# A change to a kernel

A Trainium2 kernel in raw Bass. Each change is traced through the code before it is run; then its result is given, and at the end why.

## The inputs

From the reference program:

~~~python
D_MODEL = 1024
BATCH = 1
SEQ = 512
DEPTH = 1
HEAD_DIM = 64
A_HEADS = 8
A_Q_RANK = 256
A_V_LATENT = 128
IDX_HEADS = 8
IDX_DIM = 64
B_HEADS = 8
D_FF = 2816
MAX_TOPK = 256
Q_BLOCK = 128
ROPE_THETA = 10000.0
EPS = 1e-6
A_WIDTH = A_HEADS * HEAD_DIM
B_WIDTH = B_HEADS * HEAD_DIM
IN_SPLITS = (A_Q_RANK, HEAD_DIM, A_V_LATENT, IDX_DIM, IDX_HEADS,
             B_WIDTH, B_WIDTH, B_WIDTH, D_MODEL, D_MODEL)
IN_COLS = sum(IN_SPLITS)
RET_HEADS = 8
RET_DK = 64
RET_DV = 128
DN_HEADS = 8
DN_DK = 128
DN_DV = 128
CHUNK = 128
SHORT_CONV = 4
FFN_CONV = 3
ROPE_BASE = 10000.0
GN_EPS = 1e-5
RET_QK = RET_HEADS * RET_DK
RET_V = RET_HEADS * RET_DV
DN_QK = DN_HEADS * DN_DK
DN_V = DN_HEADS * DN_DV
SPLITS = (RET_QK, RET_QK, RET_V, RET_V, DN_QK, DN_QK, DN_V, DN_V, DN_HEADS, DN_HEADS, D_MODEL, D_MODEL)
D_IN = sum(SPLITS)
DN_CONV_CH = 2 * DN_QK + DN_V
_drawn_inputs = setup_inputs
def setup_inputs(seed=0):
    out = dict(first_inputs(seed))
    for name, value in second_inputs(seed + 1).items():
        if name != "x":
            out[name + "_2"] = value
    return out
def setup_inputs(seed=0):
    import zlib
    import numpy as np
    out = dict(_drawn_inputs(seed))
    spreads = {}
    factors = {'g_ffn1': 3.939,
     'g_mix': 3.41,
     'g_cq': 6.108,
     'g_q_a': 8.0,
     'g_k_a': 8.0,
     'g_ffn2': 5.961,
     'ret_norm_g_2': 31.368,
     'dn_norm_g_2': 34.552,
     'ffn_conv_b_2': 64.0,
     'g_mix_2': 4.381,
     'g_ffn_2': 8.0}
    for name, (base, spread) in spreads.items():
        noise = np.random.default_rng([zlib.crc32(name.encode()), seed]).standard_normal(out[name].shape)
        drawn = base * np.exp(spread * noise) if base else spread * noise
        out[name] = __import__('jax').numpy.asarray(drawn.astype(out[name].dtype))
    for name, factor in factors.items():
        out[name] = (out[name] * factor).astype(out[name].dtype)
    return out
~~~

## The kernel

This version passes the check below. Parts that the changes do not touch are left out, as marked.

~~~python
import functools
import itertools
import math
import numpy as np
import concourse.bass as bass
from concourse import mybir
F32 = mybir.dt.float32
F32R = mybir.dt.float32r
I32 = mybir.dt.int32
ALU = mybir.AluOpType
ACT = mybir.ActivationFunctionType
AX = mybir.AxisListType
P = 128
T = 512
NT = T // P
D = 1024
# ... lines 17 to 22 left out
GN_EPS = 1e-5
# ... lines 24 to 32 left out
def two_blocks_kernel(nc, A, out):
    LINE = 256
    sb_next = [16640]
    def at(name, shape, dt=F32, offset=None):
# ... lines 37 to 50 left out
    work = at("work", [P, 4096])
# ... lines 52 to 60 left out
    stat = at("stat", [P, 64])
# ... lines 62 to 65 left out
    PS = nc.alloc_psum_tensor("PS", [P, 8, 512], F32)
# ... lines 67 to 87 left out
    def dve_link(ins):
        count["d"] += 1
        ins.then_inc(dve_step, 1)
        nc.vector.wait_ge(dve_step, count["d"])
# ... lines 92 to 95 left out
    def pool_link(ins):
        count["p"] += 1
        ins.then_inc(pool_step, 1)
        nc.gpsimd.wait_ge(pool_step, count["p"])
# ... lines 100 to 140 left out
    def rounds(act, u, n, size=2048):
        for j in range(u, u + n):
            round_unit(act, j, j % 2, j // 2, size)
    def lo_unit(pool, u, slot, size=2048):
        pool.wait_ge(w_hi, u + 1)
        for c in range(0, size, 1024):
            part = slice(c, c + 1024)
# ... lines 148 to 156 left out
    def unit_T(pe, u, slot, bank, k0, nk, mh, ml, first, last, ready=None, asides={}):
        pe.wait_ge(w_lo, u + 1)
        W, L = (x[:, slot, 0:nk * 512].rearrange("p (k c) -> p k c", k=nk) for x in (wh, wl))
        for k in range(nk):
            if ready:
                pe.wait_ge(ready[0], ready[1] + k0 + k + 1)
# ... lines 163 to 169 left out
    def unit_N(pe, u, bank, k0, nk, sh, sl, first, last, ready=None, free=None, asides={}):
        pe.wait_ge(w_lo, u + 1)
        W, L = (x[:, u % 2, 0:nk * 512].rearrange("p (k c) -> p k c", k=nk) for x in (wh, wl))
        for k in range(nk):
            if ready:
                pe.wait_ge(ready[0], ready[1] + k0 + k + 1)
# ... lines 176 to 218 left out
    def start_pool(pool):
# ... lines 220 to 227 left out
        pool.affine_select(out=ident[:, :], in_=ident[:, :], compare_op=ALU.not_equal, fill=1.0, base=0,
                           pattern=[[-1, P]], channel_multiplier=1).then_inc(consts_set, 1)
# ... lines 230 to 294 left out
    def norm_act(act, n, g, u, cols):
# ... lines 296 to 298 left out
        for k in range(KD):
            act.wait_ge(x_ready, KD * n + k + 1)
            act.activation(h_hi[:, k, :], xT[:, k, :], ACT.Copy, scale=gain(g, k)).then_inc(hi_ready, 1)
# ... lines 302 to 312 left out
        act.activation(rstd, PS[:, 7, :], ACT.Sqrt, bias=eps_c, scale=1.0 / D).then_inc(sd_ready, 1)
# ... lines 314 to 324 left out
    def norm_dve(dve, n, g, cols):
        sq, acc, rstd = nscr[n][:, 0:2, :], nscr[n][:, 2, :], nscr[n][:, 3, :]
        for k in range(1, KD):
# ... lines 328 to 330 left out
            dve.tensor_tensor(acc, sq[:, 0, :] if k == 1 else acc, sq[:, k % 2, :], ALU.add).then_inc(sq_used, 1)
# ... lines 332 to 470 left out
    def taps(dve, j):
# ... lines 472 to 483 left out
        for m, c in tiles:
            ins = dve.scalar_tensor_tensor(taps_out[:, m, 2:T], taps_in[:, m, 0:T - 2], col(2, c),
                                           taps_out[:, m, 2:T], ALU.mult, ALU.add)
# ... lines 487 to 500 left out
    def down_act(act, stage, steps, before=None):
# ... lines 502 to 552 left out
    def residual(dve, stage, order, steps, scale, m):
# ... lines 554 to 557 left out
        dve.scalar_tensor_tensor(xT[:, m, :], PS[:, m, :], scale, xT[:, m, :], ALU.mult, ALU.add).then_inc(x_ready, 1)
    def down_dve(dve, stage, order, steps, scale, g):
        for m in range(KD + 4):
            if m < KD:
                residual(dve, stage, order, steps, scale, m)
# ... lines 563 to 565 left out
    PER = 64
# ... lines 567 to 587 left out
    sig_b = work[:, :].rearrange("p (a b) -> p a b", a=KD)
# ... lines 589 to 591 left out
    r1, r2 = work[:, 0:1024], work[:, 1024:2048]
    rot = work[:, 2048:4096]
    off = [0, 512, 1024, 896]
    wid = [512, 384, 256, 128]
    SPAN = 1280
    stick = work[:, 0:3 * SPAN].rearrange("p (a b) -> p a b", a=3)
# ... lines 598 to 602 left out
    b_z, b_ln, b_sp, b_spm, b_acc, b_exp, b_am, b_pv, b_hi, b_lo = (
        sem("b_" + s) for s in "z ln sp spm acc exp am pv hi lo".split())
    a_dot, a_relu, a_causal, a_lg, a_lgm, a_exp, a_pr, a_pT, a_pTev, lat_T, wv_mm, a_o, a_yhi, a_ylo = (
        sem("a_" + s) for s in "dot relu causal lg lgm exp pr pT pTev latT wv o yhi ylo".split())
# ... lines 607 to 613 left out
    def bcast_h(table, heads):
        return table.unsqueeze(2).to_broadcast([P, NT, heads, 32])
    def rotate(link, src, dst, heads, cs, sn):
# ... lines 617 to 627 left out
        return v.tensor_tensor(dst[:, :, :, 32:64], a, b, ALU.add)
# ... lines 629 to 652 left out
    def fill(pe, n):
        for _ in range(n):
# ... lines 655 to 678 left out
            at_k = slice(k * cols + c * P, k * cols + (c + 1) * P)
# ... lines 680 to 744 left out
    def mid1_pool(pool):
        pool.wait_ge(x_ready, KD * 2)
        pool.memset(negone[:, :], -1.0)
        pool_link(pool.memset(lower[:, :], 0.0))
        pool.affine_select(out=negtri[:, :], in_=negone[:, :], compare_op=ALU.is_ge, fill=0.0, base=0,
                           pattern=[[-1, P]], channel_multiplier=1)
        pool.affine_select(out=lower[:, :], in_=lower[:, :], compare_op=ALU.is_ge, fill=NEG, base=0,
                           pattern=[[-1, P]], channel_multiplier=1).then_inc(m1_consts, 1)
# ... lines 753 to 762 left out
        pool.tensor_tensor(qbT[:, :, :], qbT[:, :, :], nscr[1][:, 3, :].unsqueeze(1).to_broadcast([P, 4, T]), ALU.mult).then_inc(qb_set, 1)
        los(pool, um, 1)
        for i in range(1, NT):
            pool.wait_ge(a_rused, 8 * i)
            d = score[:, soff[i] + i * P:soff[i + 1]]
            pool.affine_select(out=d, in_=d, compare_op=ALU.is_ge, fill=NEG, base=0,
                               pattern=[[-1, P]], channel_multiplier=1).then_inc(a_causal, 1)
# ... lines 770 to 779 left out
    def earlier_keys(pool, h):
        for j in range(NT):
            d = stick[:, h % 3, off[j]:off[j] + P]
            ins = pool.affine_select(out=d, in_=d, compare_op=ALU.is_gt, fill=0.0, base=0,
                                     pattern=[[1, P]], channel_multiplier=-1)
        return ins
    wiT = work[:, 3072:3584]
    wi_T = sem("wi_turned")
    wi_g, fold_i = stack(Y_B + 8192, ("wi_g", [P, KD, 32], F32), ("fold_i", [P, 32], F32))
    def fold_gain(pool, wg, fold, w, n, g):
        pool.memset(wg[:, :, n:32], 0.0)
        pool_link(pool.tensor_tensor(fold[:, :], ident[:, 0:32], ident[:, 32:64], ALU.add))
        for c in (64, 96):
            pool_link(pool.tensor_tensor(fold[:, :], fold[:, :], ident[:, c:c + 32], ALU.add))
        return pool.tensor_tensor(wg[:, :, 0:n], w[:, :, :], vecs[:, 0, g:g + KD].unsqueeze(2).to_broadcast([P, KD, n]), ALU.mult)
    def narrow_product(wg, bank):
        for k in range(KD):
            j = 32 * (k % 4)
            ins = nc.tensor.matmul(PS[j:j + 32, bank, :], wg[:, k, :], xT[:, k, :], start=k < 4, stop=k >= 4, skip_group_check=True)
# ... lines 799 to 803 left out
    def mid1_pe(pe):
# ... lines 805 to 842 left out
        turn_q(pe, rot).then_inc(qi_T, 1)
# ... lines 844 to 867 left out
    def index_pe(pe):
        n = 0
        for i in range(1, NT):
            for h in range(8):
                r = PER * (h % 2)
                if n >= 3:
                    pe.wait_ge(a_relu, n - 2)
                nc.tensor.matmul(PS[:, dot_bank(n), 0:(i + 1) * P], qiT[r:r + PER, h // 2, i * P:(i + 1) * P],
                                 kiT[r:r + PER, 0:(i + 1) * P], start=True, stop=True).then_inc(a_dot, 1)
                if n % 2 and 5 <= n <= 19:
                    fill(pe, 1)
# ... lines 879 to 896 left out
    def index_dve(dve):
        n = 0
        for i in range(1, NT):
            s = score[:, soff[i]:soff[i + 1]]
            for h in range(8):
# ... lines 902 to 905 left out
                else:
                    dve.wait_ge(a_rused, n)
                    ins = dve.scalar_tensor_tensor(s, lgi[:, n % 2, 0:(i + 1) * P], w, s, ALU.mult, ALU.add)
                ins.then_inc(a_rused, 1)
                n += 1
    def topk_round(dve, n):
# ... lines 912 to 917 left out
        if (n + 1) % (TOPK // 8) == 0:
            dve_link(dve.tensor_scalar(drop[:, soff[i]:soff[i + 1]], s, -1e38, NEG, ALU.is_ge, ALU.mult))
    def scores_of(h):
        b = 3 * (h % 2)
        return PS[:, b:b + 3, :].rearrange("p a c -> p (a c)")[:, 0:SPAN]
    def pair_scores(pe, p, left, right, done):
        for j in range(NT):
            for h in (2 * p, 2 * p + 1):
                r = PER * (h % 2)
                ins = nc.tensor.matmul(scores_of(h)[:, off[j]:off[j] + wid[j]], left[r:r + PER, p, j * P:(j + 1) * P],
                                       right[r:r + PER, p, j * P:T], start=j < NT - 1, stop=False, skip_group_check=True)
        ins.then_inc(done, 1)
    def stick_pe(pe):
        fill(pe, AHEAD)
# ... lines 932 to 934 left out
        for p in range(4):
# ... lines 936 to 938 left out
            fill(pe, STICK[0])
            if p:
                stick_out(pe, p - 1)
            fill(pe, STICK[1])
            for h in (2 * p, 2 * p + 1):
                z = scores_of(h)
                pe.wait_ge(b_spm, h + 1)
                for j in range(NT):
                    for i in range(j, NT):
                        c = off[j] + (i - j) * P
                        ins = nc.tensor.matmul(z[:, c:c + wid[i]], negtri[:, :] if i == j else negone[:, :],
                                               stick[:, h % 3, off[i]:off[i] + wid[i]], start=False, stop=i == NT - 1,
                                               skip_group_check=True)
                ins.then_inc(b_acc, 1)
                fill(pe, STICK[2 + h % 2])
        fill(pe, LATE)
        stick_out(pe, 3)
    def stick_out(pe, p):
# ... lines 957 to 959 left out
        for j in range(NT):
            for h in (2 * p, 2 * p + 1):
                r = PER * (h % 2)
                ins = nc.tensor.matmul(PS[r:r + PER, 6, j * P:T], vb[:, j, h * PER:(h + 1) * PER],
                                       stick[:, h % 3, off[j]:off[j] + wid[j]], start=j == 0, stop=j == NT - 1,
                                       skip_group_check=True)
        ins.then_inc(b_pv, 1)
    def stick_act(act):
        rounds(act, um + 1, 1)
        for p in range(4):
            act.wait_ge(b_z, p + 1)
            for h in (2 * p, 2 * p + 1):
# ... lines 972 to 974 left out
                act_link(act.activation(e, scores_of(h), ACT.Abs))
                act_link(act.activation(e, e, ACT.Exp, scale=-1.0))
                act.activation(e, e, ACT.Ln, bias=one_c).then_inc(b_ln, 1)
            for h in (2 * p, 2 * p + 1):
                act.wait_ge(b_acc, h + 1)
                act.activation(stick[:, h % 3, :], scores_of(h), ACT.Exp).then_inc(b_exp, 1)
# ... lines 981 to 989 left out
    def stick_dve(dve):
        share = 3 * (TOPK // 8) // 4
        late = 3
        def softplus(h):
            e = stick[:, h % 3, :]
            dve.wait_ge(b_ln, h + 1)
            dve.scalar_tensor_tensor(e, scores_of(h), 0.0, e, ALU.max, ALU.add).then_inc(b_sp, 1)
# ... lines 997 to 1011 left out
    def sparse_pe(pe):
        pe.wait_ge(b_exp, 8)
        for g in range(GS + LAG + 3):
            if g < GS:
                if g % 2 == 0:
# ... lines 1017 to 1019 left out
                    for h in (g % 8, g % 8 + 1):
                        r = PER * (h % 2)
                        nc.tensor.matmul(PS[:, h % 2, 0:S], qaT[r:r + PER, h // 2, i * P:(i + 1) * P],
                                         kaT[r:r + PER, 0:S], start=True, stop=True).then_inc(a_lgm, 1)
            fill(pe, SPARSE[g])
            n = g - LAG
            if n >= 4 and n % 4 == 0:
# ... lines 1027 to 1030 left out
                for pair in range(2):
                    for j in range(tiles_seen):
                        for h in (2 * pair, 2 * pair + 1):
                            r, v = PER * (h % 2), (4 * (quad % 2) + h) * PER
                            ins = nc.tensor.matmul(PS[r:r + 64, 6, pair * P:(pair + 1) * P], pn[:, j, v:v + PER],
                                                   pT[:, j, h * P:(h + 1) * P], start=j == 0, stop=j == tiles_seen - 1,
                                                   skip_group_check=True)
# ... lines 1038 to 1044 left out
    def quad_of_y(y, quad):
        i, pair = quad // 2, 2 * (quad % 2)
        return y[:, pair:pair + 2, i * P:(i + 1) * P]
    def sparse_act(act):
        for g in range(GS + LAG + 3):
            if g < GS:
# ... lines 1051 to 1054 left out
                act.activation(pr[:, g % 3, 0:S], lg[:, g % 2, 0:S], ACT.Exp, bias=rstat[:, 32 + g % 2:33 + g % 2],
# ... lines 1056 to 1070 left out
    def sparse_dve(dve):
        for g in range(GS + LAG + 3):
# ... lines 1073 to 1080 left out
            if g < GS:
# ... lines 1082 to 1087 left out
                dve_link(dve.tensor_tensor_reduce(out=lg[:, g % 2, 0:S], in0=PS[:, g % 2, 0:S], in1=chosen, scale=1.0,
                                                  scalar=TAKEN, op0=ALU.add, op1=ALU.max, accum_out=rstat[:, 52 + g % 2:53 + g % 2]))
# ... lines 1090 to 1104 left out
    kd = work[:, 2048:3072].rearrange("p (t c) -> p t c", t=NT)
    def mid1_act(act):
# ... lines 1107 to 1113 left out
        for t in range(NT):
            ins = act.activation(pn[:, t, :], PS[:, t, :], ACT.Copy, scale=rcol[:, t:t + 1])
        ins.then_inc(m1_act, 1)
        act.wait_ge(m1_sd, 1)
        act.activation(stat[:, 0:8], stat[:, 0:8], ACT.Sqrt).then_inc(m1_sd, 1)
# ... lines 1119 to 1122 left out
        for k in range(2):
            ins = act.activation(cq_hi[:, k, :], PS[:, k, :], ACT.Copy, scale=gain(G_CQ, k))
# ... lines 1125 to 1128 left out
        for m in range(4):
            act.activation(qbT[:, m, :], PS[:, 4 + m, :], ACT.Copy, scale=PER ** -0.5).then_inc(m1_act, 1)
# ... lines 1131 to 1140 left out
        act.activation(work[:, 0:2048].rearrange("p (t c) -> p t c", t=NT), PS[:, 4:8, :], ACT.Square)
# ... lines 1142 to 1146 left out
        act.activation(stat[:, 8:40], stat[:, 8:40], ACT.Sqrt).then_inc(m1_sd, 1)
# ... lines 1148 to 1160 left out
        act.activation(qaT[:, :, :], PS[:, 4:8, :], ACT.Copy, scale=PER ** -0.5).then_inc(m1_act, 1)
    def mid1_dve(dve):
        dve.wait_ge(*by_act("pn"))
        sqs = work[:, 0:1280].rearrange("p (t c) -> p t c", t=NT)
        dve_link(dve.tensor_tensor(sqs, pn[:, :, 0:320], pn[:, :, 0:320], ALU.mult))
        dve.tensor_reduce(stat[:, 0:4], sqs[:, :, 0:256], AX.X, ALU.add)
        dve_link(dve.tensor_reduce(stat[:, 4:8], sqs[:, :, 256:320], AX.X, ALU.add))
        dve.tensor_scalar(stat[:, 0:4], stat[:, 0:4], 1 / 256, EPS, ALU.mult, ALU.add)
        dve.tensor_scalar(stat[:, 4:8], stat[:, 4:8], 1 / 64, EPS, ALU.mult, ALU.add).then_inc(m1_sd, 1)
        dve.wait_ge(m1_sd, 2)
        dve_link(dve.reciprocal(stat[:, 0:8], stat[:, 0:8]))
        dve.tensor_tensor(pn[:, :, 0:256], pn[:, :, 0:256], stat[:, 0:4].unsqueeze(2).to_broadcast([P, NT, 256]),
                          ALU.mult).then_inc(cqn_set, 1)
        dve_link(dve.tensor_tensor(pn[:, :, 256:320], pn[:, :, 256:320],
                                   stat[:, 4:8].unsqueeze(2).to_broadcast([P, NT, 64]), ALU.mult))
        dve.wait_ge(m1_dma, 32)
        dve_link(dve.tensor_tensor(pn[:, :, 256:320], pn[:, :, 256:320], gk[:, :].unsqueeze(1).to_broadcast([P, NT, 64]), ALU.mult))
        for j, c0 in enumerate((256, 448)):
            src = pn[:, :, c0:c0 + 64].unsqueeze(2)
            dst = kd[:, :, j * P:j * P + 64].unsqueeze(2)
# ... lines 1181 to 1184 left out
        dve.scalar_tensor_tensor(widx[:, :, :], PS[:, 2, 0:32].rearrange("p (t h) -> p t h", t=NT), 8 ** -0.5 * 64 ** -0.5,
                                 rcol.unsqueeze(2).to_broadcast([P, NT, 8]), ALU.mult, ALU.mult).then_inc(wi_ev, 1)
# ... lines 1187 to 1194 left out
        dve_link(dve.tensor_reduce(stat[:, 8:40], work[:, 0:2048].rearrange("p (a b) -> p a b", b=64), AX.X, ALU.add))
        dve.tensor_scalar(stat[:, 8:40], stat[:, 8:40], 1 / 64, EPS, ALU.mult, ALU.add).then_inc(m1_sd, 1)
        dve.wait_ge(w_used, u1 + 6)
        dve.wait_ge(kd_T, 1)
        rv = rot.rearrange("p (t h d) -> p t h d", t=NT, d=64)
        rotate(dve_link, PS[:, 0:4, :].rearrange("p t (h d) -> p t h d", d=64), rv, 8, cos[:, 0:NT, :],
# ... lines 1201 to 1203 left out
        dve_link(dve.reciprocal(stat[:, 8:40], stat[:, 8:40]))
        q4 = qn[:, :, :].rearrange("p t (h d) -> p t h d", d=64)
        rs = stat[:, 8:40].rearrange("p (t h) -> p t h", t=NT).unsqueeze(3).to_broadcast([P, NT, 8, 64])
        dve_link(dve.tensor_tensor(q4, q4, rs, ALU.mult))
        qf = qn[:, :, :].rearrange("p t (h d) -> p (t h) d", d=64)
        dve_link(dve.tensor_tensor(qf, qf, gq[:, :].unsqueeze(1).to_broadcast([P, 32, 64]), ALU.mult))
        rotate(dve_link, q4, rqa.rearrange("p (t h d) -> p t h d", t=NT, d=64), 8, cos[:, 0:NT, :],
               sin[:, 0:NT, :]).then_inc(qa_set, 1)
    def gate_sigmoid(act, n, sig):
        act.wait_ge(g_in, 32 * (n // 2 + 1))
        part = sig[:, 4 * (n % 2):4 * (n % 2) + 4, :]
        act.activation(part, part, ACT.Sigmoid).then_inc(g_sig, 1)
# ... lines 1216 to 1220 left out
    def merge1_pe(pe):
        fill(pe, 4 * KD)
# ... lines 1223 to 1233 left out
    def merge1_dve(dve):
        for m in range(4, KD):
            branch_b(dve, m)
        for m in range(KD + 1):
            if m < KD:
# ... lines 1239 to 1243 left out
                dve.tensor_tensor(sig_a[:, m, :], sig_a[:, m, :], sig_b[:, m, :], ALU.add).then_inc(g_sum, 1)
            if m:
                dve.wait_ge(g_hi, m)
                dve.tensor_tensor(mg_lo[:, m - 1, :], sig_a[:, m - 1, :], mg_hi[:, m - 1, :].bitcast(F32),
                                  ALU.subtract).then_inc(mg_ready, 1)
    def place(offset, name, shape, dt=F32):
        return at(name, shape, dt, offset=SCOPE + offset)
    KB = 1024
    rqT, rkT = place(0, "rqT", [P, 4, T]), place(8 * KB, "rkT", [P, 4, T])
    rv, rgT = place(16 * KB, "rv", [P, NT, D]), place(32 * KB, "rgT", [P, KD, T])
# ... lines 1254 to 1261 stand in the diff
    upto = place(84 * KB, "upto", [P, P])
    seen = place(84 * KB + 512, "seen", [P, P])
    small = place(85 * KB, "small", [P, 256 + 24])
# ... lines 1265 to 1273 stand in the diff
     lv_set) = (
        sem("r_" + s) for s in ("dma rq_set rq_T rq_ev rk_set rk_T rk_ev rv_ev wb ba_mm ba_ev rg_ev sc dec sT out var "
                                "sd on T y hi lo sig sp ln g G Gn eG done diff level").split())
    loggam = [float(np.log(np.float32(1) - np.float32(2.0) ** np.float32(-5 - h))) for h in range(8)]
    ud = U["dn"]
    WIDE, IN_RET = 12, 4
    MM1 = sum(not ends_unit(j) for j in range(JOBS))
    stage2 = [place(87 * KB + 384, "stage2_0", [P, T]), at("stage2_1", [P, T], offset=ROT)]
    gates2 = nc.dram_tensor("gates2", [2 * KD, P, T], F32).ap()
    def wide_unit(o):
        return u2 + 8 + o if o < IN_RET else ud + 6 * ((o - IN_RET) // 2) + 4 + (o - IN_RET) % 2
# ... lines 1285 to 1290 left out
    def wide_mm(pe, q, bank, k0, k1):
        o, c = q // 2, q % 2
        u = wide_unit(o)
        if c == 0 and k0 == 0:
            pe.wait_ge(w_lo, u + 1)
        for k in range(k0, k1):
            s = slice(k * HALF + c * P, k * HALF + (c + 1) * P)
# ... lines 1298 to 1315 left out
    def ret_sp(sp):
        w = A['w_in_2'][0]
        for j, c0 in enumerate((0, 512, 1024, 1536)):
            if j == 0:
                for s in range(2):
                    load(sp, u2 + s, s, panel_parts(w, s, 4 * s, c0)[0:2])
                continue
            panel(sp, u2 + 2 * j, w, 0, 4, c0)
            panel(sp, u2 + 2 * j + 1, w, 4, 4, c0)
        for o in range(IN_RET):
            wide_load(sp, o)
    def block_mask(pool, m, b):
        q = P // (2 * b)
        v = m[:, :].rearrange("p (q r) -> p q r", q=q)[:, :, 0:b]
        pool_link(pool.memset(m[:, :], 0.0))
        pool_link(pool.memset(v, 1.0))
        pool_link(pool.affine_select(out=v, in_=v, compare_op=ALU.is_ge, fill=0.0, base=-b,
                                     pattern=[[-2 * b, q], [0, b]], channel_multiplier=1))
        return pool.affine_select(out=v, in_=v, compare_op=ALU.is_ge, fill=0.0, base=2 * b - 1,
                                  pattern=[[2 * b, q], [0, b]], channel_multiplier=-1)
    def ret_pool(pool):
        pool.wait_ge(x_ready, KD * 4)
        for m, op, pat, cm in ((upto, ALU.is_ge, 1, -1), (seen, ALU.is_ge, -1, 1)):
# ... lines 1339 to 1353 stand in the diff
            pool_link(pool.memset(m[:, :], 0.0))
            v = m[:, :].rearrange("p (q r) -> p q r", r=2)[:, :, (0 if base else 1):(1 if base else 2)]
            ins = pool.affine_select(out=v, in_=v, compare_op=ALU.not_equal, fill=-1.0, base=base,
                                     pattern=[[-2, P // 2], [0, 1]], channel_multiplier=1)
            pool_link(ins)
        for m in [level[b] for b in (1, 2, 4, 8, 16, 32)] + [level1T]:
            ins = pool.tensor_tensor(m[:, 0:64], m[:, 0:64], m[:, 64:P], ALU.add)
        pool_link(ins)
# ... lines 1362 to 1368 stand in the diff
        unit_N(pe, u2, 0, 0, 4, h_hi, h_lo, True, False, (h_ready, H_DONE[3]))
        unit_N(pe, u2 + 1, 0, 4, 4, h_hi, h_lo, False, True, (h_ready, H_DONE[3]), asides={7: lambda: norm_pe(pe, 3, True)})
        pe.wait_ge(sd_ready, 4)
        unit_N(pe, u2 + 2, 4, 0, 4, h_hi, h_lo, True, False)
        def turn_over(have, bank, done):
            pe.wait_ge(have, 1)
            for k in range(4):
                for t in range(NT):
                    ins = pe.transpose(PS[:, bank + k, t * P:(t + 1) * P], rot[:, t * 512 + k * P:t * 512 + (k + 1) * P], ident[:, :])
                ins.then_inc(done, 1)
        unit_N(pe, u2 + 3, 4, 4, 4, h_hi, h_lo, False, True, asides={11: lambda: turn_over(rq_set, 0, rq_T)})
        unit_N(pe, u2 + 4, 0, 0, 4, h_hi, h_lo, True, False, (h_ready, H_DONE[3] + KD), free=(rq_ev, 0))
        unit_N(pe, u2 + 5, 0, 4, 4, h_hi, h_lo, False, True, (h_ready, H_DONE[3] + KD))
        turn_over(rk_set, 4, rk_T)
        unit_N(pe, u2 + 6, 4, 0, 4, h_hi, h_lo, True, False, free=(rk_ev, 0))
        unit_N(pe, u2 + 7, 4, 4, 4, h_hi, h_lo, False, True)
        pe.wait_ge(wb_set, 1)
        pe.wait_ge(rv_ev, 1)
        narrow_product(wb_g, 0).then_inc(ba_mm, 1)
        pe.wait_ge(rv_ev, 2)
        wide_mm(pe, 0, 6, 0, 3)
        pe.wait_ge(ba_cp, 1)
        turn_narrow(baT, fold_b, 16, 1).then_inc(ba_T, 1)
        wide_mm(pe, 0, 6, 3, KD)
        pe.wait_ge(ba_ev, 1)
        ret_scores(pe, 0)
        for p in range(4):
            even, odd, a, b = 2 * p, 2 * p + 1, 2 * p + 1, 2 * p + 2
# ... lines 1397 to 1404 stand in the diff
                pe.wait_ge(p_g, 1)
                nc.tensor.matmul(PS[:, 2, 0:32], upto[:, :], small[:, 32:64], start=True, stop=True)
                nc.tensor.matmul(PS[:, 2, 32:64], ones[:, :], small[:, 32:64], start=True, stop=True).then_inc(p_G, 1)
            pe.wait_ge(rg_ev, b - 1)
            if p < 3:
                wide_mm(pe, b, 6, 0, 5)
            else:
                first_merge(pe, ua, 0, 2)
            ret_turn(pe, odd)
            if p < 3:
                wide_mm(pe, b, 6, 5, KD)
                pe.wait_ge(r_y, odd + 1)
                if p == 0:
# ... lines 1418 to 1437 stand in the diff
        for i in range(NT):
            ins = pe.transpose(PS[:, 1 + 3 * (h % 2), i * P:(i + 1) * P], ro[:, i, :], ident[:, :])
        ins.then_inc(r_T, 1)
    def ret_act(act):
        act.wait_ge(x_ready, KD * 4)
        act.dma_start(wb_raw[:, :, :], A['w_in_2'][0, :, 7168:7184].rearrange("(k p) c -> p k c", p=P)).then_inc(r2_dma, 16)
        act.dma_start(alog, A['dn_a_log_2'][0].partition_broadcast(P)).then_inc(r2_dma, 16)
        act.dma_start(dtb, A['dn_dt_bias_2'][0].partition_broadcast(P)).then_inc(r2_dma, 16)
        rounds(act, u2 + 3, 1)
        rounds(act, u2 + 4, 1)
        for k in range(4):
            scaled_high(act, 3, k, u2)
        for k in range(4):
            act.wait_ge(rq_T, k + 1)
            act.activation(rqT[:, k, :], PS[:, k, :], ACT.Copy).then_inc(rq_ev, 1)
        rounds(act, u2 + 5, 1)
        for k in range(4, KD):
            scaled_high(act, 3, k, u2)
        rounds(act, u2 + 6, 1)
# ... lines 1457 to 1463 stand in the diff
        act.activation(rv[:, :, 512:1024], PS[:, 4:8, :], ACT.Copy).then_inc(rv_ev, 1)
        rounds(act, u2 + 9, 1)
        act.wait_ge(ba_ev, 1)
        act.activation(beta, ba[:, :, 0:8], ACT.Sigmoid).then_inc(p_sig, 1)
        act.wait_ge(p_sp, 1)
        act_link(act.activation(kdf, Gn, ACT.Abs))
# ... lines 1470 to 1478 stand in the diff
            for h in (even, odd):
                act.wait_ge(r_var, h + 1)
                act.activation(stat[:, 32:36], stat[:, 32:36], ACT.Sqrt).then_inc(r_sd, 1)
# ... lines 1482 to 1490 stand in the diff
                act.activation(dlast, dlast, ACT.Exp)
                act.activation(kdf, kdf, ACT.Exp).then_inc(p_eG, 1)
# ... lines 1493 to 1508 stand in the diff
        each = rcol.unsqueeze(2).to_broadcast([P, NT, 32])
        dve.wait_ge(rcol_set, 2)
        dve.tensor_tensor(rcos, cos[:, NT:2 * NT, :], each, ALU.mult)
        dve_link(dve.tensor_tensor(rsin, sin[:, NT:2 * NT, :], each, ALU.mult))
        dve.wait_ge(w_used, u2 + 2)
        rotate(dve_link, PS[:, 0:4, :].rearrange("p t (h d) -> p t h d", d=64), rv4, 8, rcos, rsin).then_inc(rq_set, 1)
        scaled_dve(dve, 3, G_MIX2, 0, 4)
        scaled_dve(dve, 3, G_MIX2, 4, KD)
        dve.wait_ge(w_used, u2 + 4)
        dve.wait_ge(rq_T, 4)
        rotate(dve_link, PS[:, 4:8, :].rearrange("p t (h d) -> p t h d", d=64), rv4, 8, rcos, rsin).then_inc(rk_set, 1)
# ... lines 1520 to 1525 stand in the diff
        dve.wait_ge(r2_dma, 48)
        dve.wait_ge(ba_ev, 1)
        dve.tensor_tensor(Gn, ba[:, :, 8:16], dtb.unsqueeze(1).to_broadcast([P, NT, 8]), ALU.add).then_inc(p_sp, 1)
        dve.wait_ge(p_ln, 1)
        dve_link(dve.scalar_tensor_tensor(gl, Gn, 0.0, kdf, ALU.max, ALU.add))
        dve.scalar_tensor_tensor(gl, gl, -1.0, alog.unsqueeze(1).to_broadcast([P, NT, 8]), ALU.mult, ALU.mult).then_inc(p_g, 1)
# ... lines 1532 to 1548 stand in the diff
            ret_gate(dve, even)
            ret_normed(dve, odd)
            ret_low(dve, even)
            ret_gate(dve, odd)
            if p == 0:
                dve.wait_ge(p_G, 1)
                dve_link(dve.tensor_copy(small[:, 64:96], PS[:, 2, 0:32]))
                dve.tensor_copy(small[:, 160:192], PS[:, 2, 32:64])
                dve_link(dve.tensor_tensor(small[:, 128:160], PS[:, 2, 32:64], small[:, 64:96], ALU.subtract))
                dve.tensor_scalar(small[:, 128:160], small[:, 128:160], 0.0, None, ALU.min).then_inc(p_Gn, 1)
            if p == 2:
                dve.wait_ge(p_eG, 1)
                dve.wait_ge(p_sig, 1)
                dve.tensor_tensor(bG, bG, beta, ALU.mult).then_inc(p_done, 1)
        ret_low(dve, 7)
    def ret_stats(h):
        st6 = rstat[:, 0:24].rearrange("p (c s) -> p c s", c=NT)
        return st6, rstat[:, 24 + 8 * (h % 2):32 + 8 * (h % 2)].rearrange("p (c s) -> p c s", c=NT)
    def ret_moments(dve, h):
        st6, mv = ret_stats(h)
        dve.wait_ge(r_out, h + 1)
        for c in range(NT):
            ins = dve.bn_stats(st6[:, c, :], PS[:, 3 * (h % 2), c * P:(c + 1) * P])
        dve_link(ins)
# ... lines 1573 to 1579 stand in the diff
        dve_link(dve.reciprocal(stat[:, 32:36], stat[:, 32:36]))
        if h:
            dve.wait_ge(r_T, h)
        for c in range(NT):
            ins = dve.tensor_scalar(ro[:, c, :], PS[:, 3 * (h % 2), c * P:(c + 1) * P], mv[:, c, 0:1],
                                    stat[:, 32 + c:33 + c], ALU.subtract, ALU.mult)
        ins.then_inc(r_on, 1)
    def ret_gate(dve, h):
        dve.wait_ge(r_T, h + 1)
        dve.wait_ge(rg_ev, h + 1)
        dve.scalar_tensor_tensor(rgT[:, h, :], PS[:, 1 + 3 * (h % 2), :], gain(G_RET, h), rgT[:, h, :], ALU.mult,
                                 ALU.mult).then_inc(r_y, 1)
    def ret_low(dve, h):
        dve.wait_ge(r_hi, h + 1)
        dve.tensor_tensor(yr_lo[:, h, :], rgT[:, h, :], yr_hi[:, h, :].bitcast(F32), ALU.subtract).then_inc(r_lo, 1)
    M1 = place(0, "M1", [P, KD, T])
    do_hi, do_lo = place(16 * KB, "do_hi", [P, KD, T], F32R), place(32 * KB, "do_lo", [P, KD, T], F32R)
    sig_r, sig_d = place(48 * KB, "sig_r", [P, KD, T]), place(64 * KB, "sig_d", [P, KD, T])
    mh2, ml2 = place(48 * KB, "mh2", [P, KD, T], F32R), place(0, "ml2", [P, KD, T], F32R)
# ... lines 1599 to 1606 left out
    def first_merge(pe, u, k0, k1):
        n, lead = (u - ua) // 2, 4 * ((u - ua) % 2)
        if k0 == 0:
            pe.wait_ge(w_lo, u + 1)
        for k in range(k0, k1):
# ... lines 1612 to 1645 left out
    def branch_part(pe, u, bank, k0, k1):
        if k0 % 4 == 0:
            pe.wait_ge(w_lo, u + 1)
        for k in range(k0, k1):
# ... lines 1650 to 1662 left out
    def merge2b_act(act):
        rounds(act, ub + 3, 1)
        act.wait_ge(g_in, IN1 + 32)
        for n in range(2):
            part = sig_r[:, 4 * n:4 * n + 4, :]
            act.activation(part, part, ACT.Sigmoid).then_inc(g_sig, 1)
        rounds(act, ub + 4, 1, 1024)
        act.wait_ge(gd_in, 32)
        for n in range(2):
            part = sig_d[:, 4 * n:4 * n + 4, :]
            act.activation(part, part, ACT.Sigmoid).then_inc(g_sig, 1)
# ... lines 1674 to 1678 left out
    def merge2b_dve(dve):
        dve.wait_ge(M1_copied, 5)
        for n in range(2):
            dve.wait_ge(g_sig, SIG1 + n + 1)
            part = M1[:, 4 * n:4 * n + 4, :]
            dve.tensor_tensor(part, part, sig_r[:, 4 * n:4 * n + 4, :], ALU.mult).then_inc(g_mul, 1)
        for n in range(2):
# ... lines 1686 to 1689 left out
            for m in range(4 * n, 4 * n + 5):
                if m < 4 * n + 4:
                    dve.wait_ge(g_mul, MUL1 + 2 + m + 1)
                    dve.tensor_tensor(sig_d[:, m, :], sig_d[:, m, :], M1[:, m, :], ALU.add).then_inc(g_sum, 1)
# ... lines 1694 to 1697 left out
    dz = place(32 * KB, "dz", [P, KD, T])
    cv = place(48 * KB, "cv", [P, 6, T])
    wkb, wkd, wvb, wAT, waT = (place((60 + 4 * j) * KB, "w_" + n, [P, 2, T]) for j, n in enumerate(("kb", "kd", "vb", "AT", "aT")))
    wE, wX, wT, wU = (work[:, 1024 * j:1024 * (j + 1)].rearrange("p (e t) -> p e t", e=2) for j in range(4))
    cin = wvb[:, :, :]
    sums = work[:, 0:512]
    ssq, rk2, rk = rstat[:, 0:16], rstat[:, 16:24], rstat[:, 24:32]
    rate, krate, obias, oss = (rstat[:, 32 + 8 * j:40 + 8 * j] for j in range(4))
    Sst = place(86 * KB + 384, "Sst", [P, 2, P])
    POINTS = {
        "pe": "kT sT Grow kk At vT u o oT".split(),
# ... lines 1709 to 1720 left out
    def per_head(arr, pp):
        return arr[:, :, 2 * pp:2 * pp + 2].rearrange("p c h -> p h c").unsqueeze(3).to_broadcast([P, 2, NT, P])
    def chunks(x):
        return x.rearrange("p e (c j) -> p e c j", c=NT)
    def everywhere(m):
        return m[:, :].unsqueeze(1).to_broadcast([P, 2 * NT, P])
# ... lines 1727 to 1773 left out
    def delta_pe(pe):
        mm = nc.tensor.matmul
        for pp in range(4):
# ... lines 1777 to 1792 left out
            for g in range(4):
                ins = mm(PS[32 * g:32 * g + 32, 0, :], ones[:, 0:32], work[:, 512 * g:512 * (g + 1)], start=True, stop=True)
# ... lines 1795 to 1806 left out
            for e in range(2):
                for c in range(NT):
                    G = Gn[:, c, 2 * pp + e:2 * pp + e + 1]
                    ins = pe.transpose(tile_of(PS, 4 + e, c), G.to_broadcast([P, P]), ident[:, :])
# ... lines 1811 to 1831 left out
            for l, b in enumerate(LEVELS):
# ... lines 1833 to 1849 left out
                for e in range(2):
                    pe.wait_ge(d_Xm, n + e + 1)
                    t_bank, u_bank = tu_banks(l, e)
                    for c in range(NT):
                        part = slice(c * 32, (c + 1) * 32)
                        for r in (0, 64):
                            o = other(r)
                            mm(PS[r:r + 64, t_bank, part], block_of(Uc, e, c, o), halves(block_of_X(e, c, o), b)[0],
                               start=True, stop=True)
                        for o in (0, 64):
                            ins = mm(PS[o:o + 64, u_bank, part], block_of_X(e, c, o), halves(block_of(Uc, e, c, o), b)[1],
# ... lines 1861 to 1918 left out
    def panel_b(pe, u, k0, k1):
        if k0 == 4:
            pe.wait_ge(w_lo, u + 1)
        for k in range(k0, k1):
# ... lines 1923 to 1959 left out
    def delta_act(act):
        for pp in range(4):
# ... lines 1962 to 1968 left out
            at_point(act.activation(work[:, 0:2048], cv[:, 0:4, :], ACT.Square), "act")
# ... lines 1970 to 1974 left out
            at_point(act.activation(wX, PS[:, 4:6, :], ACT.Exp), "act")
            await_point(act, "dve", pp, "eD")
            at_point(act.activation(wE, wE, ACT.Exp, scale=-1.0), "act")
# ... lines 1978 to 2011 left out
    def conv_taps(dve, pp, lo, hi, src):
        def tap_of(back):
            for a in range(lo, hi):
# ... lines 2015 to 2018 left out
                else:
                    ins = dve.scalar_tensor_tensor(cv[:, a, back:T], src[:, a - lo, 0:T - back], tap, cv[:, a, back:T],
                                                   ALU.mult, ALU.add)
# ... lines 2022 to 2028 left out
    def scaled_v(dve, pp, bank):
        await_point(dve, "pe", pp, "vT")
        by = rk.rearrange("p (e c) -> p e c", e=2).unsqueeze(3).to_broadcast([P, 2, NT, P])
        at_point(nc.vector.tensor_tensor(chunks(wvb[:, :, :]), chunks(PS[:, bank:bank + 2, :]), by, ALU.mult), "dve")
    def delta_dve(dve):
        tt = nc.vector.tensor_tensor
        for pp in range(4):
# ... lines 2036 to 2040 left out
            await_point(dve, "pe", pp, "sT")
            at_point(dve.tensor_scalar(ssq.rearrange("p (g c) -> p g c", g=4),
                                       PS[:, 1, :].rearrange("p (c g s) -> p g c s", g=4, s=32)[:, :, :, 0], EPS, None, ALU.add),
# ... lines 2044 to 2052 left out
            at_point(tt(chunks(wkb[:, :, :]), chunks(PS[:, 2:4, :]), krate3.unsqueeze(3).to_broadcast([P, 2, NT, P]), ALU.mult),
# ... lines 2054 to 2070 left out
            def start_block(dst, src, mask, half):
                for r in (0, 64):
                    o = half(r)
                    ins = tt(blocks(dst[o:o + 64, :]), quarters(src, r, r),
                             mask[r:r + 64, 0:64].unsqueeze(1).to_broadcast([64, 2 * NT, 64]), ALU.mult)
                dve_link(ins)
                return tt(blocks(dst), blocks(dst), ident_c[:, :].unsqueeze(1).to_broadcast([P, 2 * NT, 64]), ALU.add)
# ... lines 2078 to 2087 left out
            for l, b in enumerate(LEVELS):
                n = 2 * (ROUNDS * pp + l)
                for e in range(2):
                    dve.wait_ge(d_X, n + e + 1)
                    mask = level[b][:, 0:64].unsqueeze(1).to_broadcast([P, NT, 64])
# ... lines 2093 to 2099 left out
                for e in range(2):
                    dve.wait_ge(d_TU, n + e + 1)
                    part = slice(e * 256, (e + 1) * 256)
                    first, second = halves(Tc[:, part], b)[0], halves(Uc[:, part], b)[1]
# ... lines 2104 to 2115 left out
            for c in range(NT):
# ... lines 2117 to 2120 left out
                if c < NT - 1:
                    for e in range(2):
# ... lines 2123 to 2125 left out
                        else:
                            h = 2 * pp + e
                            ins = dve.scalar_tensor_tensor(Sst[:, e, :], Sst[:, e, :], dlast[:, c, h:h + 1], PS[:, 6 + e, P:2 * P],
                                                           ALU.mult, ALU.add)
                        ins.then_inc(d_S, 1)
            await_point(dve, "act", pp, "osq")
            dve_link(dve.tensor_reduce(oss, chunks(wE), AX.X, ALU.add))
            at_point(dve.scalar_tensor_tensor(oss, oss, 1 / P, obias, ALU.mult, ALU.add), "dve")
            await_point(dve, "act", pp, "osd")
            dve_link(dve.reciprocal(oss, oss))
            rs = oss.rearrange("p (e c) -> p e c", e=2).unsqueeze(3).to_broadcast([P, 2, NT, P])
# ... lines 2137 to 2149 left out
    def last_down_pe(pe):
        u0 = U["dn2"]
        def turn_x(ts):
            for t in ts:
                for k in range(KD):
                    nc.tensor.matmul(PS[:, 2 * t + k // 4, (k % 4) * P:(k % 4 + 1) * P], xT[:, k, t * P:(t + 1) * P], ident[:, :],
                                     start=k % 4 == 0, stop=False, is_transpose=True, skip_group_check=True)
        def products(i, s, t, c):
# ... lines 2158 to 2161 left out
            nc.tensor.matmul(dst, a, w, start=False, stop=False, skip_group_check=True)
            nc.tensor.matmul(dst, a, l, start=False, stop=False, skip_group_check=True)
            return nc.tensor.matmul(dst, b, w, start=False, stop=stop, skip_group_check=True)
# ... lines 2165 to 2190 left out
    def final_act(act):
        act.activation(stat[:, 63:64], eps_c, ACT.Sqrt)
        for t in range(NT):
            for c in range(2):
                act.wait_ge(dn_done, BANKS_DONE + 2 * t + c + 1)
                act.activation(sq_out[:, c, :], PS[:, 2 * t + c, :], ACT.Square, scale=D ** -0.5,
# ... lines 2197 to 2201 left out
        act.activation(outn[:, 3, 0:SHARE], PS[:, 6, 0:SHARE], ACT.Copy, scale=rcol[:, 3:4]).then_inc(hf_ready, 1)
# ... lines 2203 to 2206 left out
    def final_dve(dve):
# ... lines 2208 to 2212 left out
        for t in range(NT):
            dve.wait_ge(sq_ready, SQ + 2 * t + 1)
            dve.tensor_scalar(biased[:, t:t + 1], mean_sq[:, 2 * t:2 * t + 1], EPS, None, ALU.add).then_inc(ss_ready, 1)
# ... lines 2216 to 2361 left out
~~~

## The check

Each version is built for the chip and then run in the instruction-level simulator with its race detector on. The run must end, and the outputs must be finite and agree with the reference within bounds. A version can fail by a data race, a semaphore race, a deadlock, NaN or inf, wrong values, a read of memory that it has not written, or a refusal by the build. The simulator fills memory that was never written with NaN and refuses most reads of bytes that still belong to an earlier tile.

## Change 1, to the kernel above

~~~diff
--- before.py
+++ after.py
@@ -1254,8 +1254,11 @@
     yr_hi, yr_lo = place(48 * KB, "yr_hi", [P, KD, T], F32R), place(64 * KB, "yr_lo", [P, KD, T], F32R)
     wb_raw = place(64 * KB, "wb_raw", [P, KD, 16])
     wb_g, fold_b = place(65 * KB, "wb_g", [P, KD, 32]), place(66 * KB, "fold_b", [P, 32])
-    diff = place(80 * KB, "diff", [P, T])
-    diffi = place(78 * KB, "diffi", [P, T], I32)
+    r_ipos = place(86 * KB + 512, "r_ipos", [P, 2, 8], I32)
+    tabs = place(86 * KB + 576, "tabs", [P, 80])
+    r_pos, r_arg = (tabs[:, c:c + 16].rearrange("p (a h) -> p a h", a=2) for c in (0, 24))
+    r_kds = tabs[:, 40:48]
+    r_lg, r_kd, r_inv, r_eps, r_g = tabs[:, 16:24], tabs[:, 48:56], tabs[:, 56:64], tabs[:, 64:72], tabs[:, 72:76]
     level = {2 ** n: place(80 * KB + 512 * n, f"level{2 ** n}", [P, P]) for n in range(6)}
     ident_c = place(83 * KB, "ident_c", [P, 64])
     level1T = place(80 * KB + 3584, "level1T", [P, P])
@@ -1265,9 +1268,9 @@
     beta, gl, Gn, bG, kdf, dlast = (small[:, 32 * j:32 * j + 32].rearrange("p (c h) -> p c h", c=NT) for j in range(6))
     alog, dtb = small[:, 224:232], small[:, 232:240]
     ba = place(85 * KB + 280 * 4, "ba", [P, NT, 16])
-    dec = work[:, 0:1024].rearrange("p (a b) -> p a b", a=2)
-    sT = work[:, 1024:3584].rearrange("p (a b) -> p a b", a=2)
-    ro = work[:, 3584:4096].rearrange("p (c v) -> p c v", c=NT)
+    sT = work[:, 0:1024].rearrange("p (a b) -> p a b", a=2)
+    ro = work[:, 1024:1536].rearrange("p (c v) -> p c v", c=NT)
+    rS = work[:, 1536:1920].rearrange("p (c v) -> p c v", c=NT - 1)
     u2 = U["ret"]
     (r2_dma, rq_set, rq_T, rq_ev, rk_set, rk_T, rk_ev, rv_ev, wb_set, ba_mm, ba_ev, rg_ev, r_sc, r_dec,
      r_sT, r_out, r_var, r_sd, r_on, r_T, r_y, r_hi, r_lo, p_sig, p_sp, p_ln, p_g, p_G, p_Gn, p_eG, p_done, diff_set,
@@ -1339,15 +1342,20 @@
             pool_link(pool.memset(m[:, :], 1.0))
             pool_link(pool.affine_select(out=m[:, :], in_=m[:, :], compare_op=op, fill=0.0, base=0,
                                          pattern=[[pat, P]], channel_multiplier=cm))
-        pool_link(pool.iota(diffi[:, :], pattern=[[1, T]], base=0, channel_multiplier=-1))
-        pool_link(pool.tensor_copy(diff[:, :], diffi[:, :]))
-        pool.affine_select(out=diff[:, 0:P], in_=diff[:, 0:P], compare_op=ALU.is_ge, fill=1e7, base=0,
-                           pattern=[[1, P]], channel_multiplier=-1).then_inc(diff_set, 1)
+        pool.iota(r_ipos[:, 0, :], pattern=[[0, 8]], base=1, channel_multiplier=1)
+        pool_link(pool.iota(r_ipos[:, 1, :], pattern=[[0, 8]], base=P - 1, channel_multiplier=-1))
+        for h in range(8):
+            ins = pool.memset(r_lg[:, h:h + 1], loggam[h])
+        pool_link(ins)
+        for h in range(8):
+            ins = pool.memset(r_g[PER * (h % 2):PER * (h % 2 + 1), h // 2:h // 2 + 1], math.exp(P * loggam[h]))
+        pool_link(ins)
+        pool_link(pool.tensor_copy(r_pos, r_ipos[:, :, :]))
+        pool.tensor_tensor(r_arg, r_pos, r_lg.unsqueeze(1).to_broadcast([P, 2, 8]), ALU.mult).then_inc(diff_set, 1)
         los(pool, u2 + 2, 2)
         pool.wait_ge(r2_dma, 48)
         fold_gain(pool, wb_g, fold_b, wb_raw, 16, G_MIX2).then_inc(wb_set, 1)
         los(pool, u2 + 4, 9)
-        pool.wait_ge(r_dec, 8)
         for b in (2, 4, 8, 16, 32):
             pool_link(block_mask(pool, level[b], b))
         for m, base in ((level[1], -1), (level1T, 0)):
@@ -1362,7 +1370,7 @@
         pool_link(pool.tensor_tensor(ident_c[:, :], ident[:, 0:64], ident[:, 64:P], ALU.add))
         pool.memset(small[:, 240:241], 0.0).then_inc(lv_set, 1)
         los(pool, U["merge2a"] + 1, 3)
-    baT = work[:, 2048:2560]
+    baT = work[:, 1024:1536]
     ba_cp, ba_T = sem("ba_copied"), sem("ba_turned")
     def ret_pe(pe):
         await_early(pe, "dn1")
@@ -1397,8 +1405,7 @@
             if p:
                 pe.wait_ge(rg_ev, a - 1)
             wide_mm(pe, a, 7, 0, 4)
-            ret_out(pe, even)
-            ret_out(pe, odd)
+            ret_outs(pe, p)
             wide_mm(pe, a, 7, 4, KD)
             ret_turn(pe, even)
             if p == 0:
@@ -1418,20 +1425,34 @@
                     pe.wait_ge(p_Gn, 1)
                 ret_scores(pe, p + 1)
         first_merge(pe, ua, 2, 4)
-    def ret_out(pe, h):
-        pe.wait_ge(r_sT, h + 1)
-        for i in range(NT):
-            for j in range(i + 1):
-                c = off[j] + (i - j) * P
-                ins = nc.tensor.matmul(PS[:, 3 * (h % 2), i * P:(i + 1) * P], sT[:, h % 2, c:c + P],
-                                       rv[:, j, h * P:(h + 1) * P], start=j == 0, stop=j == i)
-        ins.then_inc(r_out, 1)
+    def ret_outs(pe, p):
+        def out_of(h, i):
+            return PS[:, 3 * (h % 2), i * P:(i + 1) * P]
+        pair = (2 * p, 2 * p + 1)
+        for h in pair:
+            pe.wait_ge(r_sT, h + 1)
+            for i in range(NT):
+                nc.tensor.matmul(out_of(h, i), sT[:, h % 2, i * P:(i + 1) * P], rv[:, i, h * P:(h + 1) * P],
+                                 start=i == 0, stop=i == 0, skip_group_check=True)
+        pe.wait_ge(r_dec, p + 2)
+        for i in range(1, NT):
+            for h in pair:
+                r = PER * (h % 2)
+                ins = nc.tensor.matmul(out_of(h, i), rqT[r:r + PER, p, i * P:(i + 1) * P], rS[r:r + PER, i - 1, :],
+                                       start=False, stop=True, skip_group_check=True)
+                if i == NT - 1:
+                    ins.then_inc(r_out, 1)
     def ret_scores(pe, p):
         for j in range(NT):
             for h in (2 * p, 2 * p + 1):
-                r = PER * (h % 2)
-                ins = nc.tensor.matmul(scores_of(h)[:, off[j]:off[j] + wid[j]], rkT[r:r + PER, p, j * P:(j + 1) * P],
-                                       rqT[r:r + PER, p, j * P:T], start=True, stop=True)
+                r, part = PER * (h % 2), slice(j * P, (j + 1) * P)
+                nc.tensor.matmul(PS[:, 3 * (h % 2), part], rkT[r:r + PER, p, part], rqT[r:r + PER, p, part],
+                                 start=True, stop=True)
+        for j in range(NT - 1):
+            for h in (2 * p, 2 * p + 1):
+                r, k0 = PER * (h % 2), j * 512 + h * PER
+                ins = nc.tensor.matmul(PS[r:r + PER, 2, j * P:(j + 1) * P], rot[:, k0:k0 + PER], rv[:, j, h * P:(h + 1) * P],
+                                       start=True, stop=True)
         ins.then_inc(r_sc, 1)
     def ret_turn(pe, h):
         pe.wait_ge(r_on, h + 1)
@@ -1457,7 +1478,11 @@
         for k in range(4):
             act.wait_ge(rk_T, k + 1)
             act.activation(rkT[:, k, :], PS[:, 4 + k, :], ACT.Copy, scale=PER ** -0.5).then_inc(rk_ev, 1)
-        rounds(act, u2 + 7, 2)
+        rounds(act, u2 + 7, 1)
+        act.wait_ge(diff_set, 1)
+        act.activation(r_kd, r_arg[:, 1, :], ACT.Exp)
+        act.activation(r_inv, r_arg[:, 0, :], ACT.Exp, scale=-1.0).then_inc(r_dec, 1)
+        rounds(act, u2 + 8, 1)
         act.wait_ge(w_used, u2 + 6)
         act.activation(rv[:, :, 0:512], PS[:, 0:4, :], ACT.Copy).then_inc(rv_ev, 1)
         act.wait_ge(w_used, u2 + 8)
@@ -1470,9 +1495,6 @@
         act_link(act.activation(kdf, kdf, ACT.Exp, scale=-1.0))
         act.activation(kdf, kdf, ACT.Ln, bias=one_c)
         act.activation(alog, alog, ACT.Exp).then_inc(p_ln, 1)
-        act.wait_ge(diff_set, 1)
-        for h in range(2):
-            ret_decay(act, h)
         ret_gate_silu(act, 0)
         for p in range(4):
             even, odd = 2 * p, 2 * p + 1
@@ -1482,9 +1504,6 @@
             ret_gate_silu(act, odd)
             ret_hi(act, even)
             rounds(act, u2 + 10 + p, 1)
-            if p < 3:
-                ret_decay(act, even + 2)
-                ret_decay(act, odd + 2)
             if p == 1:
                 act.wait_ge(p_Gn, 1)
                 act.activation(bG, Gn, ACT.Exp)
@@ -1493,16 +1512,14 @@
             if p < 3:
                 ret_gate_silu(act, even + 2)
             ret_hi(act, odd)
-    def ret_decay(act, h):
-        if h >= 2:
-            act.wait_ge(r_sT, h - 1)
-        act.activation(dec[:, h % 2, :], diff[:, :], ACT.Exp, scale=loggam[h]).then_inc(r_dec, 1)
     def ret_gate_silu(act, h):
         act.wait_ge(*wide_done(h))
         act.activation(rgT[:, h, :], PS[:, 6 + h % 2, :], ACT.Silu).then_inc(rg_ev, 1)
     def ret_hi(act, h):
         act.wait_ge(r_y, h + 1)
         act.activation(yr_hi[:, h, :], rgT[:, h, :], ACT.Copy).then_inc(r_hi, 1)
+    def tiles1(x):
+        return x.rearrange("p (c v) -> p c v", c=NT)
     def ret_dve(dve):
         rv4 = rot.rearrange("p (t h d) -> p t h d", t=NT, d=64)
         rcos, rsin = (nscr[3][:, 2, c:c + P].rearrange("p (t d) -> p t d", t=NT) for c in (0, P))
@@ -1520,6 +1537,10 @@
         dve.wait_ge(ba_mm, 1)
         dve.wait_ge(rk_T, 4)
         dve.tensor_copy(baT, PS[:, 0, :]).then_inc(ba_cp, 1)
+        dve.wait_ge(r_dec, 1)
+        dve_link(dve.tensor_scalar(r_kds, r_kd, PER ** -0.5, None, ALU.mult))
+        dve.tensor_tensor(rv4, rv4, r_kds.unsqueeze(1).unsqueeze(3).to_broadcast([P, NT, 8, PER]), ALU.mult)
+        dve_link(dve.scalar_tensor_tensor(r_eps, r_inv, GN_EPS, r_inv, ALU.mult, ALU.mult))
         dve.wait_ge(ba_T, 1)
         dve.tensor_tensor(ba[:, :, :], PS[:, 1, 0:64].rearrange("p (t h) -> p t h", t=NT),
                           rcol.unsqueeze(2).to_broadcast([P, NT, 16]), ALU.mult).then_inc(ba_ev, 1)
@@ -1532,17 +1553,18 @@
         for p in range(4):
             even, odd = 2 * p, 2 * p + 1
             dve.wait_ge(r_sc, p + 1)
+            if p:
+                dve.wait_ge(r_out, 2 * p)
+            each_chunk = upto[:, :].unsqueeze(1).to_broadcast([P, NT, P])
             for h in (even, odd):
-                dve.wait_ge(r_dec, h + 1)
-                if h >= 2:
-                    dve.wait_ge(r_out, h - 1)
-                z = scores_of(h)
-                for j in range(NT):
-                    c = slice(off[j], off[j] + wid[j])
-                    ins = dve.tensor_tensor(sT[:, h % 2, c], z[:, c], dec[:, h % 2, 0:wid[j]], ALU.mult)
-                ins.then_inc(r_sT, 1)
-                if h % 2 == 0 and h:
-                    ret_low(dve, h - 1)
+                dve.scalar_tensor_tensor(tiles1(sT[:, h % 2, :]), tiles1(PS[:, 3 * (h % 2), :]), r_inv[:, h:h + 1], each_chunk,
+                                         ALU.mult, ALU.mult).then_inc(r_sT, 1)
+            dve_link(dve.tensor_copy(rS[:, 0, :], PS[:, 2, 0:P]))
+            dve_link(dve.scalar_tensor_tensor(rS[:, 1, :], rS[:, 0, :], r_g[:, p:p + 1], PS[:, 2, P:2 * P], ALU.mult, ALU.add))
+            dve.scalar_tensor_tensor(rS[:, 2, :], rS[:, 1, :], r_g[:, p:p + 1], PS[:, 2, 2 * P:3 * P], ALU.mult,
+                                     ALU.add).then_inc(r_dec, 1)
+            if p:
+                ret_low(dve, even - 1)
             ret_moments(dve, even)
             ret_normed(dve, even)
             ret_moments(dve, odd)
@@ -1573,7 +1595,8 @@
         for c in range(NT):
             ins = dve.bn_aggr(mv[:, c, :], st6[:, c, :])
         dve_link(ins)
-        dve.tensor_scalar(stat[:, 32:36], mv[:, :, 1:2].rearrange("p c s -> p (c s)"), GN_EPS, None, ALU.add).then_inc(r_var, 1)
+        dve.tensor_scalar(stat[:, 32:36], mv[:, :, 1:2].rearrange("p c s -> p (c s)"), r_eps[:, h:h + 1], None,
+                          ALU.add).then_inc(r_var, 1)
     def ret_normed(dve, h):
         st6, mv = ret_stats(h)
         dve.wait_ge(r_sd, h + 1)
~~~

### Trace

1. The hunks, in order.
- H1: `diff`, `diffi` go; `r_ipos` (64 B at 86 KB+512) and `tabs` (320 B at 86 KB+576) come, with column views.
- H2: `dec` goes; `sT` = work 0:1024, `ro` = 1024:1536, `rS` = 1536:1920.
- H3: Pool builds `r_lg`, `r_g`, `r_pos`, `r_arg`, raises `diff_set`; its `r_dec` 8 wait goes.
- H4: `baT` moves to work 1024:1536.
- H5, H6: `ret_outs`; `ret_scores` writes banks 0, 3 and bank 2 columns 0:384, reading `rot`, `rv`.
- H7: ScalarE writes `r_kd`, `r_inv`, raises `r_dec`.
- H8 to H10: `ret_decay` goes; `tiles1` comes.
- H11: VectorE writes `r_kds`, scales `rv4`, writes `r_eps`.
- H12: VectorE masks `sT`, builds `rS`, raises `r_dec`.
- H13: `r_eps` replaces `GN_EPS`.

2. Placement, as offsets from 86 KB. `ba` starts at 85 KB+1120 = +96 and is 256 B, ending at +352. `r_ipos` covers +512..576 and `tabs` +576..896; `stage2_0` starts at 87 KB+384 = +1408. `Sst` (+384..1408) overlaps both. It belongs to the delta phase, and its first write is in lines left out. Inside `tabs`: `r_pos` 0:16, `r_lg` 16:24, `r_arg` 24:40, `r_kds` 40:48, `r_kd` 48:56, `r_inv` 56:64, `r_eps` 64:72, `r_g` 72:76, all disjoint.

3. Pool. The two iotas and the memset groups write disjoint bytes, each group closed by `pool_link`. The eight `r_g` memsets cover partitions 0:64 and 64:128 for columns 0..3. The final multiply reads `r_pos` and `r_lg`, both linked earlier. The removed `r_dec` 8 wait protected `diff` at 80 KB..82 KB from the `level` masks. `diff` is gone, and Pool still passes `x_ready` and `los(pool, u2 + 4, 9)` first. `yr_lo` ends at exactly 80 KB, so there is no overlap.

4. `r_dec` count. ScalarE gives 1, then VectorE gives one per pair: 2, 3, 4, 5. PE waits for `p + 2` = 2, 3, 4, 5. Can two sources meet one wait? VectorE increments only after its own `dve.wait_ge(r_dec, 1)`, so ScalarE's increment is always first. VectorE's increment for p+1 needs `r_sc` p+2, which PE gives after its wait for p+2. The values are unambiguous. The increment sits on the `r_inv` activation, not on the `r_kd` one ahead of it. The Trainium skill, PSUM, calls the ScalarE queue strict FIFO but gives no completion order; the two are adjacent with no hazard between them, so this is a small risk.

5. Scaling `rv4` in place. PE's reads of `rot` for the key transposes are done at `dve.wait_ge(rk_T, 4)`. `rotate`'s last write raised `rk_set`, which PE awaited before raising `rk_T`, so that write is ordered too. `r_kds` is linked before use. The scaling has no link itself, but the `r_eps` instruction behind it is linked and `ba_ev` is raised later; PE runs `pe.wait_ge(ba_ev, 1)` before `ret_scores(pe, 0)`. `baT` has left work 2048:2560, so `rot` survives. `ro` overwrites `baT` only after `r_sd`, long after `ba_T`. In `ret_scores`, k0 = j·512 + h·64 peaks at 1024+448+64 = 1536, inside `rot`.

6. Bank 2 against `p_G`. At p = 0, `ret_outs` waits for `r_dec` 2, so VectorE's reads of `PS[:, 2, 0:384]` have finished before the `upto` and `ones` matmuls write `PS[:, 2, 0:64]`. VectorE reads those after `p_G`, and PE passes `p_Gn` before `ret_scores(pe, 1)`. For later pairs, `ret_scores(p + 1)` follows the `r_dec` p+2 wait. Banks 0 and 3 are rewritten after `r_y` ≥ odd+1, raised by `ret_gate(odd)` after `ret_normed(odd)`. `rS` and `sT` rewrites wait for `r_out` 2p, raised on the i = 3 matmuls, and the Trainium skill, TensorE, states that matmuls finish in program order.

7. Written bits in `ret_outs`. For bank 0, i = 0 has `start=True` and clears the bits of the whole bank on all four quadrants. i = 1..3 find clear bits, overwrite the old scores and set the bits. The state matmuls then add on columns 128:512. Banks 0 and 3 are separate. Scores were consumed by `r_sT` h+1 before the overwrite. Row tiles 0 and 64 write different banks. The bank 2 matmuls use K = 128 and different quadrants, each `start=True`, with no accumulation. The group check is skipped for the open groups at i = 1..3.

8. Values, with γ per head and s, t local positions. `sT[s, t]` = k·q/8 · γ^-(s+1) for t ≥ s (`upto` keeps column − partition ≥ 0). The reference intra term has γ^(t−s), so the new one is the reference divided by γ^(t+1). The chunk state uses keys scaled by γ^(127−s)/8. From the previous chunk the reference needs γ^(128+t−s) = γ^(t+1)·γ^(127−s), the same factor. `rS[1]` = `rS[0]`·γ^128 + KV1 and `rS[2]` = `rS[1]`·γ^128 + KV2, with `r_g` halves matching r = 0 and 64. Output partitions are t, so the scale c = γ^-(t+1) = `r_inv[t]`. The variance grows by c², and `r_eps` = c·1e-5·c matches, so the norm cancels c. The largest c is (32/31)^128 ≈ e^4.06 ≈ 58: finite, with modest rounding.

9. Legality. Each new VectorE instruction has at most one PSUM tensor input, with pointer scalars in SBUF, all from partition 0. `rS` is fully written on 128 partitions, since both heads fill bank 2. The `rv4` broadcast has three free dims, like the `rs` multiply. The iota has a zero step into int32; the Trainium skill does not say whether that is refused. Lines 1573 to 1579 show no guard on `stat[:, 32:36]` that changed.

10. Deadlock. ScalarE's `diff_set` wait is met early, before Pool's `los`. VectorE needs `r_dec` 1 before `ba_ev`; ScalarE raises it after `rounds(act, u2 + 7, 1)` and before its `ba_ev` wait. PE at p = 0 waits for `r_sc`-driven `r_sT` and `r_dec` 2, which VectorE gives with no wait on later PE work. `ret_low(even - 1)` now follows the `r_dec` increment and needs `r_hi` even, from `r_y` of the previous pair. No cycle appears.

11. Weighing. No printed line leads to a certain fault. The riskiest new access is PE's read of the scaled `rot` in `ret_scores`, closed by `pe.wait_ge(ba_ev, 1)`. Residual risks are the `r_kd` write without its own increment, the `Sst` overlap with `tabs`, and the earlier `level` writes. The forecast is a pass.

Verdict before the run: it passes the check (chance of passing: 76 in 100).

### Result

The version passed the check.

## Why change 1 passed

A near version failed with a data race:

~~~text
RaceCondition: Serialization hazard (Pool instruction with Q7 core 4 writing SBUF partitions 64-79 then Pool instruction with Q7 core 0 writing SBUF partitions 64-79): the earlier instruction is Pool instruction #315 and engine Pool is only synchronized with Pool instructions through #312 when the current instruction issues; two Q7 cores both reading, or both writing, the same 16 SBUF partitions at the same time can corrupt data and hang the Pool engine (seen on trn2 hardware). Make the Pool engine wait for the earlier instruction's completion before it issues the current one.
Earlier instruction:
[cut]
~~~

From that version to this one:

~~~diff
--- before.py
+++ after.py
@@ -1346,6 +1346,9 @@
         pool_link(pool.iota(r_ipos[:, 1, :], pattern=[[0, 8]], base=P - 1, channel_multiplier=-1))
         for h in range(8):
-            pool.memset(r_lg[:, h:h + 1], loggam[h])
-            pool.memset(r_g[PER * (h % 2):PER * (h % 2 + 1), h // 2:h // 2 + 1], math.exp(P * loggam[h]))
+            ins = pool.memset(r_lg[:, h:h + 1], loggam[h])
+        pool_link(ins)
+        for h in range(8):
+            ins = pool.memset(r_g[PER * (h % 2):PER * (h % 2 + 1), h // 2:h // 2 + 1], math.exp(P * loggam[h]))
+        pool_link(ins)
         pool_link(pool.tensor_copy(r_pos, r_ipos[:, :, :]))
         pool.tensor_tensor(r_arg, r_pos, r_lg.unsqueeze(1).to_broadcast([P, 2, 8]), ALU.mult).then_inc(diff_set, 1)
~~~

The weakest place was the new Pool table setup in `ret_pool`. The `r_lg` memsets span all partitions from start 0. The `r_g` memsets for odd h start at partition `PER * (h % 2)` = 64.

In a Pool compute instruction the Q7 cores are counted from the operand's start partition. So partitions 64-79 are written by core 4 in a full-width memset and by core 0 in an odd-h `r_g` memset. The message states the deciding rule: two Q7 cores writing the same 16 SBUF partitions at the same time is a hazard, and the columns being disjoint does not help here. Consecutive Pool instructions are no barrier between cores.

The near version interleaved both memsets in one loop with no link. Its message shows core 4, then core 0, on 64-79: likely `r_lg[:, 1:2]` followed by `r_g[64:128, 0:1]`.

The passing version splits the loops. The `pool_link(ins)` after the `r_lg` loop makes Pool wait before any start-64 memset. The second `pool_link(ins)` likely does the same before the full-width `tensor_copy(r_pos, ...)`; dropping it alone was not run. Inside the `r_g` loop, even and odd h write partitions 0:64 and 64:128, so no two cores share partitions.

The trace in hindsight. The pass was reached without the real cause. Step 3 noted "each group closed by `pool_link`" but rested on "disjoint bytes". The near version also wrote disjoint bytes and raced, through two Q7 cores on partitions 64-79. Step 11 ranked the scaled `rot` read as riskiest and left the Pool memsets out. Recounted, one number is off: in step 5, k0 peaks at 1024+448 = 1472, and 1536 is the end of the slice `k0:k0 + PER`, which still lies inside `rot`. Step 2 (`Sst` over `tabs`) and the `rounds` and `los` waits in steps 3 and 10 rested on left-out lines. In the simulator the pass settles the `Sst` overlap, the `r_kd` write without its own increment, the earlier `level` writes and the zero-step iota. It settles none of them for the chip.

To carry over. When a change adds Pool instructions whose operands start at different partitions but overlap in partitions, and both read or both write those partitions, check that a wait that covers the earlier one, or an explicit drain, stands between them, even where the columns are disjoint.
